# A change to a kernel

A Trainium2 kernel in raw Bass. Each change is traced through the code before it is run; then its result is given, and at the end why.

## The inputs

From the reference program:

~~~python
D_MODEL = 1024
BATCH = 1
SEQ = 512
DEPTH = 1
N_MIXERS = 2
N_META = 16
FOX_HEADS = 16
FOX_HEAD_DIM = D_MODEL // FOX_HEADS
FOX_Q_BLOCK = 128
HGRN_EXPAND = 128
HGRN_HEADS = D_MODEL // HGRN_EXPAND
HGRN_DK = HGRN_EXPAND
HGRN_DV = D_MODEL // HGRN_HEADS
HGRN_CHUNK = 64
FFN_HIDDEN = -(-8 * D_MODEL // (3 * 256)) * 256
N_FOX = (DEPTH + N_MIXERS - 1) // N_MIXERS
N_HGRN = DEPTH // N_MIXERS
EPS = 1e-6
GLA_HEADS = 4
GLA_DK = D_MODEL // 2 // GLA_HEADS
GLA_DV = D_MODEL // GLA_HEADS
GLA_GATE_RANK = 16
GLA_GATE_TAU = 16.0
GLA_CHUNK = 64
GLA_IN = 2 * GLA_HEADS * GLA_DK + GLA_HEADS * GLA_DV + GLA_GATE_RANK + GLA_HEADS * GLA_DV
MLA_HEADS = 8
MLA_NOPE = 128
MLA_ROPE = 64
MLA_V = D_MODEL // MLA_HEADS
MLA_Q_LORA = D_MODEL // 4
MLA_KV_LORA = D_MODEL // 8
MLA_IN = MLA_Q_LORA + MLA_KV_LORA + MLA_ROPE
MLA_SCALE = (MLA_NOPE + MLA_ROPE) ** -0.5
ROPE_THETA = 10000.0
Q_BLOCK = 128
MOE_GROUPS = 8
MOE_PER_GROUP = 8
MOE_EXPERTS = MOE_GROUPS * MOE_PER_GROUP
def setup_inputs(seed=0):
    out = dict(first_inputs(seed))
    for name, value in second_inputs(seed + 1).items():
        if name != "x":
            out[name + "_2"] = value
    return out
def setup_inputs(seed=0):
    import zlib
    import numpy as np
    out = dict(_drawn_inputs(seed))
    spreads = {}
    factors = {'attn_norm': 3.454, 'fox_q_norm': 5.936, 'fox_k_norm': 4.235, 'ffn_norm': 4.125}
    for name, (base, spread) in spreads.items():
        noise = np.random.default_rng([zlib.crc32(name.encode()), seed]).standard_normal(out[name].shape)
        drawn = base * np.exp(spread * noise) if base else spread * noise
        out[name] = __import__('jax').numpy.asarray(drawn.astype(out[name].dtype))
    for name, factor in factors.items():
        out[name] = (out[name] * factor).astype(out[name].dtype)
    return out
~~~

## The kernel

This version passes the check below. Parts that the changes do not touch are left out, as marked.

~~~python
from contextlib import ExitStack
import concourse.bass as bass
from concourse import mybir
F32 = mybir.dt.float32
F32R = mybir.dt.float32r
I32 = mybir.dt.int32
U32 = mybir.dt.uint32
ALU = mybir.AluOpType
ACT = mybir.ActivationFunctionType
AX = mybir.AxisListType.X
P = 128
EPS = 1e-6
NEG = -1e30
W_SLOTS = 2
CK_SLOTS = 4
# ... lines 16 to 19 left out
class Count:
    def __init__(self, eng, sem):
        self.eng, self.sem, self.n = eng, sem, 0
# ... lines 23 to 25 left out
    def wait(self):
        self.eng.wait_ge(self.sem, self.n)
    def link(self, ins):
        self.inc(ins)
        self.wait()
def wait(eng, sem, value):
    if not isinstance(value, int) or value > 0:
        eng.wait_ge(sem, value)
def program(nc, x, meta_tokens, attn_norm, ffn_norm, final_norm, fox_w_in, fox_b_f, fox_q_norm, fox_k_norm,
            fox_w_out, ffn_w_in, ffn_w_out, attn_norm_2, ffn_norm_2, final_norm_2, gla_w_in, gla_w_gate,
            gla_b_gate, gla_out_norm, gla_w_o, moe_w_group, moe_w_expert, moe_w1, moe_w3, moe_w2, out):
    _, SEQ, D = x.shape
    META = meta_tokens.shape[0]
    T = SEQ // P
    KD = D // P
    HEADS = fox_b_f.shape[1]
# ... lines 42 to 46 left out
    GH = 4
    GK = gla_w_gate.shape[2] // GH
    GV = gla_out_norm.shape[1]
    RANK = gla_w_gate.shape[1]
    QK = GH * GK
    CH = 64
    NCH = SEQ // CH
# ... lines 54 to 67 left out
    with ExitStack() as ctx:
        def sb(name, cols, dt=F32):
            return ctx.enter_context(nc.sbuf_tensor(name, [P, cols], dt))
        def sem(name):
            return ctx.enter_context(nc.semaphore(name))
        ps = ctx.enter_context(nc.psum_tensor("ps", [P, 8 * 512], F32))
        def bank(b, n=1):
            return ps[:, b * 512:(b + n) * 512]
# ... lines 76 to 79 left out
        big, bigr = with_halves("big", 16384, 0, 16384)
        xres_t = sb("xres", T * D)
        hT_t, hTr = with_halves("hT", KD * SEQ, 0, KD * SEQ)
        xn_t = sb("xn", T * D)
        mkv = sb("mkv", 2 * D)
        arena, arenar = with_halves("arena", 6144, 0, 6144)
# ... lines 86 to 94 left out
        ident = sb("ident", P)
# ... lines 96 to 117 left out
        hT = wring[:, W_SLOTS * 4096:].rearrange("p (k s) -> p k s", k=KD)
        hTh = [hTr[:, k * SEQ:(k + 1) * SEQ] for k in range(KD)]
        xn = xn_t[:, :].rearrange("p (t d) -> p t d", t=T)
# ... lines 121 to 143 left out
        PTm = [[arena[0:META, 3712 + 2 * CB + (2 * i + e) * P:3712 + 2 * CB + (2 * i + e + 1) * P] for e in range(2)] for i in range(2)]
        gateT = [xn_t[:, p * SEQ:(p + 1) * SEQ] for p in range(PAIRS)]
        scr = [arena[:, 4096:5120], arena[:, 5120:6144]]
        newton = arena[:, 4096:4096 + 9 * HEADS]
        gain_rows = arena[0:NGAIN, 0:P]
        fT = arena[0:HEADS, 1536:1536 + SEQ]
        early_halves = [(arenar[:, a:a + 512], arenar[:, b:b + 512]) for a, b in ((0, 512), (1152, 2176), (3712, 4224))]
        sg = [arena[:, 0:512], arena[:, 512:1024]]
        prod = [arena[:, 1024:1536], arena[:, 1536:2048]]
# ... lines 153 to 155 left out
        hTl_first = [bigr[:, (k // 2) * 4 * D + 3 * D + (k % 2) * SEQ:(k // 2) * 4 * D + 3 * D + (k % 2 + 1) * SEQ] for k in range(KD)]
        hTl_later = [bigr[:, 12288 + k * SEQ:12288 + (k + 1) * SEQ] for k in range(KD)]
        qT = big[:, 0:2048].rearrange("p (h s) -> p h s", h=GH)
        kT = big[:, 2048:4096].rearrange("p (h s) -> p h s", h=GH)
# ... lines 160 to 170 stand in the diff
        s_w = [sem(f"weights_in_{i}") for i in range(W_SLOTS)]
# ... lines 172 to 178 stand in the diff
        s_small = sem("small_in")
        s_first = sem("first_weights_in")
        s_hm = sem("meta_halves_ready")
        s_gz = sem("gain_rows_zeroed")
# ... lines 183 to 226 left out
        s_mH = sem("gate_up_done")
        s_silu = sem("silu_done")
        s_hid = sem("hidden_ready")
        s_x2 = sem("x2_ready")
# ... lines 231 to 237 stand in the diff
        s_gpl = sem("gla_pool_step")
        s_gq = sem("gla_q_decayed")
        s_gr = sem("gla_gate_gained")
        s_reset = sem("chunk_starts_set")
        s_gU = sem("gla_units")
        s_kst = sem("k_state_ready")
        s_atm = sem("attn_masked")
        s_U = sem("state_update_ready")
        s_S2 = sem("state_ready")
        s_in = sem("chunk_out_done")
        s_gss = sem("gla_squares")
        s_go = sem("gla_out_ready")
# ... lines 250 to 287 left out
        tiles, tile_names, tile_at, tile_ready, tile_release = [], [], {}, {}, {}
        slot_count = [0] * W_SLOTS
        chunks, chunk_at = [], {}
        released = []
        n_ck = [0]
        def add_tile(name, cols, parts, release=None, ends=None, hold=None):
            w = len(tiles)
            slot = w % W_SLOTS
            k = max(a + n for a, n, _, _ in parts)
            view = wring[:, slot * 4096:slot * 4096 + k * cols].rearrange("p (k n) -> p k n", k=k)
            slot_count[slot] += 16 * len(parts)
            if release is None:
                chunk_at[name] = len(chunks)
                for c in range(k if cols == 512 else 1):
                    chunks.append((name, c) if cols == 512 else (name, None))
                    if ends is None or c < k - 1 and cols == 512:
                        n_ck[0] += 1
                        released.append((s_ck, n_ck[0]))
                    else:
                        released.append(ends)
                release = hold or (s_lo, len(chunks))
            tile_names.append(name)
            tiles.append((slot, [(view[:, a:a + n, c:c + s.shape[2]], s) for a, n, c, s in parts], release))
            tile_at[name], tile_ready[name], tile_release[name] = view, (s_w[slot], slot_count[slot]), release
        META_EARLY = (("k", 1), ("v", 0), ("v", 1))
        unitsB = []
        for name, j in (("k", 0), ("f", 0), ("k", 1), ("q", 0), ("q", 1), ("g", 0), ("g", 1), ("v", 0), ("v", 1)):
            c0 = {"q": 0, "k": D, "v": 2 * D, "g": 3 * D, "f": 4 * D}[name] + j * 512
            cols = HEADS if name == "f" else 512
            parts = [(0, KD, 0, W0[:, :, c0:c0 + cols])]
# ... lines 318 to 320 left out
            else:
# ... lines 322 to 324 left out
                ends = (s_mB, len(unitsB))
# ... lines 326 to 345 left out
        for f0, f1 in halves:
            for j in range(f0 // 2, f1 // 2):
                add_tile(f"in{j}", 512, [(0, KD, 0, WI[:, :, j * 256:(j + 1) * 256]),
                                         (0, KD, 256, WI[:, :, FH + j * 256:FH + (j + 1) * 256])], ends=(s_mH, 2 * (j + 1)))
            for j in range(2):
                n_out += 4
                out_tiles[f0, j] = []
                for a in range(f0, f1, 8):
                    n = min(8, f1 - a)
                    add_tile(f"out{j}_{a}", 512, [(0, n, 0, W2[:, a:a + n, j * 512:(j + 1) * 512])],
                             ends=(s_mO, n_out) if a + n == f1 else None)
                    out_tiles[f0, j].append((f"out{j}_{a}", a, n))
        ffn_end = len(chunks)
        n_ck[0] -= CK_SLOTS - 1
        unitsG = []
        for name, c0, n in (("a", 2 * QK + D, 1), ("q", 0, 1), ("k", QK, 1), ("v", 2 * QK, 2), ("r", 2 * QK + D + RANK, 2)):
            for j in range(n):
                if name == "a":
                    unitsG.append((name, 0, 0, "D"))
                elif name != "r":
                    for t in range(T):
                        unitsG.append((name, j, t, {"q": "A", "k": "D", "v": "D"}[name]))
# ... lines 368 to 379 stand in the diff
        NR = GROUPS + EXPERTS
        rtw = mkv[:, 0:KD * NR].rearrange("p (k n) -> p k n", k=KD)
        out_done = n_out + 8
        NORMS = [(0, 0)] + [v for t in range(1, T) for v in ((0, t), (1, t - 1))] + [(1, T - 1)]
        def last_together(end):
            for c in range(end - CK_SLOTS, end):
                released[c] = released[end - 1]
        def chunk_views(c):
            name, k = chunks[c]
            src = tile_at[name] if k is None else tile_at[name][:, k, :]
            if 0 <= c - attn_end < len(early_halves):
                return (src,) + early_halves[c - attn_end]
            o = (c % CK_SLOTS) * 1024
# ... lines 393 to 396 left out
        for end in (wo_end, ffn_end, len(chunks)):
            last_together(end)
        def high_half(act, c):
            name, k = chunks[c]
# ... lines 401 to 403 left out
            elif c == 4 or c == chunk_at[name] and name != "k0":
                act.wait_ge(*tile_ready[name])
            if c >= CK_SLOTS:
                act.wait_ge(*released[c - CK_SLOTS])
            if c == attn_end:
                act.wait_ge(s_qkt, 2 * PAIRS + 1)
                act.wait_ge(s_S, NS - T)
                act.wait_ge(s_mx, 2 * (NS - T))
# ... lines 412 to 431 stand in the diff
            s, n = tile_ready[name]
            pe.wait_ge(s, n)
        NS = PAIRS * T
        OB, QB = 6, 7
# ... lines 436 to 446 left out
        at13 = [big[:, 0:4096], big[:, 6144:10240], wring[:, 4096:8192], wring[:, 0:4096], big[:, 12288:16384], hT_t[:, :]]
        at2 = [big[:, 4096:6144], big[:, 10240:12288], wring[:, tail:tail + 2048], wring[:, tail + 2048:tail + 4096],
# ... lines 449 to 499 left out
        def _(sp):
# ... lines 501 to 508 left out
            for w, (slot, dmas, release) in enumerate(tiles):
                name = tile_names[w]
                if name == "g1":
                    sp.wait_ge(s_eD, evacs(unitsB, first_of["cm", 0]))
# ... lines 513 to 529 left out
                if w == W_SLOTS - 1:
                    sp.dma_start(bf[:, :], fox_b_f.to_broadcast([P, HEADS])).then_inc(s_small, 16)
                    sp.dma_start(outn[:, :], gla_out_norm.to_broadcast([P, GV])).then_inc(s_small, 16)
# ... lines 533 to 548 left out
            sp.wait_ge(s_go, GH * T)
# ... lines 550 to 586 left out
        def _(act):
# ... lines 588 to 590 left out
            rows = 0
            for v, n in ((attn_norm, KD), (ffn_norm, KD), (attn_norm_2, KD), (gla_b_gate, GH)):
                act.dma_start(gain_rows[rows:rows + n, :], v[0].rearrange("(k p) -> k p", p=P)).then_inc(s_gin, 16)
                rows += n
            for i, v in enumerate((fox_q_norm, fox_k_norm)):
                for e in range(2):
                    act.dma_start(gain_rows[rows + i:rows + i + 1, e * HD:(e + 1) * HD], v).then_inc(s_gin, 16)
# ... lines 598 to 601 left out
            def squares(n, t, src, rows=P):
                n = squared[0]
                squared[0] += 1
                wait(act, s_ss, n - 1)
                act.activation(scr[n % 2][0:rows, :], src, ACT.Square, accum_out=ss[0:rows, t:t + 1]).then_inc(s_ss, 1)
# ... lines 607 to 613 left out
            def high_halves(first, end, before):
                for c in range(first, end):
                    before(c)
                    high_half(act, c)
# ... lines 618 to 625 left out
            def headsq(n, src, rows=P):
                if n >= 2:
                    act.wait_ge(s_rs, n - 1)
                act.activation(scr[n % 2][0:rows, :], src, ACT.Square).then_inc(s_sqh, 1)
            def proj_out(tile):
                for u, (name, j, t, eng) in enumerate(unitsB):
                    if eng == "A" and (name, j) == tile:
# ... lines 633 to 641 left out
                        else:
                            act.copy(qkvg[:, t, o:o + 512], bank(u % 8)).then_inc(s_eA, 1)
            g_at = chunk_at["g0"]
            def before_chunk(c):
# ... lines 646 to 654 left out
                if n == 0:
                    act.wait_ge(s_eA, evacs(unitsB, first_of["q", 1] + 2))
                    act.wait_ge(s_eD, evacs(unitsB, first_of["q", 1] + 3))
# ... lines 658 to 691 left out
            def pt_out(s):
                i = s % T
                for e in range(2):
# ... lines 695 to 702 left out
                    act.copy(PT[s % 2][e][:, 0:P * (i + 1)], ptbank(e)[:, 0:P * (i + 1)]).then_inc(s_ptA, 1)
            def out_high(p):
                act.wait_ge(s_prod, p + 1)
                act.copy(hTh[p], prod_o).then_inc(s_ohi, 1)
# ... lines 707 to 733 left out
            def silus(c):
                for j in range(FT // 2):
                    if chunk_at[f"in{j}"] + KD - 1 + CK_SLOTS == c:
                        for f in (2 * j, 2 * j + 1):
# ... lines 738 to 740 left out
                            act.activation(sg[f % 2], bank((2 * f) % 8), ACT.Silu).then_inc(s_silu, 1)
            high_halves(wo_end + CK_SLOTS, ffn_end, silus)
# ... lines 743 to 748 left out
            high_halves(ffn_end, ffn_end + CK_SLOTS, lambda c: None)
            tp_out(2, gcols[:, 2 * KD:3 * KD])
            def gla_proj_out(kind):
                for u, (name, j, t, eng) in enumerate(unitsG):
                    if name == kind:
                        act.wait_ge(s_mG, u + 1)
                        if name == "q":
# ... lines 756 to 766 stand in the diff
                act.activation(Ex[0], D1, ACT.Exp, scale=1 / TAU).then_inc(s_gac, 1)
                act.activation(Ex[1], D1, ACT.Exp, scale=-1 / TAU).then_inc(s_gac, 1)
                act.activation(Ex[2], gg[:, h, :], ACT.Exp, scale=1 / TAU).then_inc(s_gac, 1)
                act.activation(Ex[3], D2, ACT.Exp, scale=1 / TAU).then_inc(s_gac, 1)
                act.activation(decay[:, h * NCH:(h + 1) * NCH].rearrange("p (c a) -> p c a", a=1),
                               gg[:, h, :].rearrange("p (c s) -> p c s", c=NCH)[:, :, CH - 1:CH],
                               ACT.Exp, scale=1 / TAU).then_inc(s_gac, 1)
            def before_gla(c):
                c -= ffn_end
# ... lines 776 to 798 stand in the diff
                act.wait_ge(s_res, 29 + t)
                squares(5, t, xres[:, t, :])
            tp_out(4, None)
            act.wait_ge(s_oh, 1)
# ... lines 803 to 806 left out
            def xT_out(b, j):
                act.wait_ge(s_mx1, b + 1)
                wait(act, s_gu, b - 1)
                act.copy(xeT[j % 2].rearrange("p k c -> p (k c)"), bank(j % 2)[:, 0:KD * C]).then_inc(s_mxA, 1)
            def silu(b, j):
                act.wait_ge(s_gu, b + 1)
                wait(act, s_mhid, b - 1)
                act.activation(msg[j % 2][0:C, :], bank(2 + j % 2)[0:C, 0:P], ACT.Silu)
                act.activation(msg[j % 2][G2:G2 + C, :], bank(2 + j % 2)[G2:G2 + C, 0:P], ACT.Silu).then_inc(s_msl, 1)
            def y_out(b, j):
# ... lines 817 to 819 left out
                act.copy(ye[j % 2][:, 0:512], bank(6 + j % 2)[0:C, :]).then_inc(s_myA, 1)
# ... lines 821 to 837 left out
            with act.If(n_over > 0):
                with act.Fori(0, n_over) as i:
                    act.wait_ge(s_mx1, i + (EXPERTS + 1))
                    act.copy(xeT[0].rearrange("p k c -> p (k c)"), bank(0)[:, 0:KD * C]).then_inc(s_mxA, 1)
                    act.wait_ge(s_gu, i + (EXPERTS + 1))
                    act.activation(msg[0][0:C, :], bank(2)[0:C, 0:P], ACT.Silu)
                    act.activation(msg[0][G2:G2 + C, :], bank(2)[G2:G2 + C, 0:P], ACT.Silu).then_inc(s_msl, 1)
                    act.wait_ge(s_my, i + (EXPERTS + 1))
                    act.wait_ge(s_ys[0], i * 16 + 8 * EXPERTS)
                    act.copy(ye[0][:, 0:512], bank(6)[0:C, :]).then_inc(s_myA, 1)
# ... lines 848 to 851 left out
        def _(pe):
# ... lines 853 to 863 left out
            def three(out, lhs, rhs, start, stop):
                pe.matmul(out, lhs[1], rhs[0], start=start, stop=False)
                pe.matmul(out, lhs[0], rhs[1], start=False, stop=False)
                return pe.matmul(out, lhs[0], rhs[0], start=False, stop=stop)
            def chunk(name, k):
                c = chunk_at[name] + (k or 0)
                pe.wait_ge(s_lo, c + 1)
                return chunk_views(c)[1:]
# ... lines 872 to 875 left out
            pe.transpose(bank(6)[:, 0:NGAIN], gain_rows, ident[0:NGAIN, 0:NGAIN]).then_inc(s_gT, 1)
# ... lines 877 to 882 left out
            def free(units, u, sA, sD):
                if u >= 8:
                    v = u - 8
                    pe.wait_ge(sA if units[v][3] == "A" else sD, evacs(units, v))
            def project(units, first, name, j, n, hTl, moving, sA, sD, done):
                mine = [u for u, v in enumerate(units) if v[:2] == (name, j) and v[2] < T]
                tile = ("g" if n else "") + f"{name}{j}"
                for k in range(KD):
# ... lines 891 to 903 left out
                    if k < KD - 1:
                        last.then_inc(s_ck, 1)
# ... lines 906 to 933 left out
            def forget_by_token():
                u = first_of["ft", 0]
                pe.wait_ge(s_eD, evacs(unitsB, u - 1))
# ... lines 937 to 953 left out
            def decay_rows():
# ... lines 955 to 961 left out
                pe.transpose(bank((u + 1) % 8)[0:HEADS, 0:META], ncc[0:META, T * HEADS:(T + 1) * HEADS],
                             ident[0:META, 0:META]).then_inc(s_mB, 1)
            def meta_keys():
                pe.wait_ge(s_kam, 1)
                pe.wait_ge(s_eA, evacs(unitsB, unit_of["v", 0, T - 2]))
                pe.wait_ge(s_eD, evacs(unitsB, unit_of["v", 0, T - 1]))
# ... lines 968 to 1009 left out
            def pv(s):
# ... lines 1011 to 1015 left out
                for j in range(-1, i + 1):
                    for e in range(2):
                        h = 2 * p + e
                        o = bank(OB)[e * HD:(e + 1) * HD, i * P:(i + 1) * P]
                        if j < 0:
                            last = pe.matmul(o, mkv[0:META, D + h * HD:D + (h + 1) * HD], PTm[s % 2][e], start=True, stop=False,
                                             skip_group_check=True)
# ... lines 1023 to 1037 left out
            def banks_free(units, sA, sD):
                pe.wait_ge(sA, sum(v[3] == "A" for v in units))
                pe.wait_ge(sD, sum(v[3] == "D" for v in units))
# ... lines 1041 to 1056 left out
            def output_sums(group, items, banks_ready, done=None, together=False):
                n = len(items)
                body = items[:n - CK_SLOTS] if together else items
                for i, (name, k, x, ready) in enumerate(body):
# ... lines 1061 to 1068 left out
                    if i < n - 1:
                        last.then_inc(s_ck, 1)
# ... lines 1071 to 1085 left out
            for j in range(2):
                output_sums(j, [(f"wo{j}", k, (hTh[k], hTl_first[k]), lambda k=k: pe.wait_ge(s_olo, k + 1)) for k in range(KD)],
# ... lines 1088 to 1094 left out
            for f0, f1 in halves:
                for i in range(f0 // 2, f1 // 2):
                    for k in range(KD):
# ... lines 1098 to 1112 left out
                        if k < KD - 1:
                            last.then_inc(s_ck, 1)
# ... lines 1115 to 1120 left out
            w = chunk("ga0", None)
            for k in range(KD):
                halves_ready(2, k)
                last = three(bank(0)[0:RANK, :], tuple(v[:, k, :] for v in w), (hTh[k], hTl_later[k]), k == 0, k == KD - 1)
            last.then_inc(s_mG, 1)
            project(unitsG, False, "q", 0, 3, hTl_later, False, s_gA, s_gD, s_mG)
            for u, (name, j, t, eng) in enumerate(unitsG):
                if name == "z":
                    free(unitsG, u, s_gA, s_gD)
                    pe.wait_ge(s_gD, 1)
                    pe.matmul(bank(u % 8), wgate[0:RANK, t * P:(t + 1) * P], alrT[0:RANK, :], start=True, stop=True).then_inc(s_mG, 1)
# ... lines 1132 to 1186 stand in the diff
            pe.wait_ge(s_rtw, 32)
            w = rtw
            for k in range(KD):
                if k % 2:
# ... lines 1191 to 1193 left out
                last = pe.matmul(bank(0)[0:NR, :], w[:, k, :], hT[:, k, :], start=(k == 0), stop=(k == KD - 1))
            last.then_inc(s_rt, 1)
            pe.wait_ge(s_lgT, 1)
            for t in range(T):
                last = pe.transpose(bank(1)[:, t * NR:(t + 1) * NR], lgT[:, t * P:(t + 1) * P], ident[0:NR, 0:NR])
# ... lines 1199 to 1216 left out
            def A(b, j, n):
                pe.wait_ge(s_xe[j % X_SLOTS], n)
                wait(pe, s_mxA, b - 1)
# ... lines 1220 to 1228 left out
            def B(b, j, n_w):
                pe.wait_ge(s_e13[j], n_w)
                pe.wait_ge(s_mxA, b + 1)
                wait(pe, s_mhid, b - 1)
# ... lines 1233 to 1239 left out
            def Ct(b, j):
                pe.wait_ge(s_mhid, b + 1)
                wait(pe, s_mhTe, b)
# ... lines 1243 to 1250 left out
            def Dy(b, j, n_w):
                pe.wait_ge(s_mhTe, b + 1)
                pe.wait_ge(s_e2[j], n_w)
                wait(pe, s_myA, b - 1)
                wait(pe, s_myD, b - 1)
# ... lines 1256 to 1293 left out
        def _(dve):
            me = Count(dve, s_dve)
            roots = Count(dve, s_ms)
            def rms_scale(dst, src, n):
                roots.inc(dve.tensor_scalar(dst, src, 1.0 / n, EPS, ALU.mult, ALU.add))
                dve.wait_ge(s_pw, roots.n)
            def tp_out(n, gain):
                for k in range(KD):
                    dve.wait_ge(s_tpA, KD * n + k + 1)
                    lo = (hTl_later if n else hTl_first)[k]
                    if gain is not None:
                        dve.scalar_tensor_tensor(out=lo, in0=bank(k), scalar=gain[:, k:k + 1], in1=hTh[k], op0=ALU.mult,
# ... lines 1306 to 1314 stand in the diff
                dve.tensor_scalar(xn[:, t, :], xres[:, t, :], rstd[:, t:t + 1], None, ALU.mult).then_inc(s_xn, 1)
            dve.memset(gain_rows, 1.0).then_inc(s_gz, 1)
            dve.memset(zf[:, :], 0.0).then_inc(s_gz, 1)
            me.link(dve.memset(ssq[:, :], 1.0))
            def root_of(v, mean):
                roots.inc(dve.tensor_scalar(v, mean, 1.0 / D, EPS, ALU.mult, ALU.add))
# ... lines 1321 to 1323 left out
            def scaled_tile(t):
                dve.wait_ge(s_pw, t + 2)
                dve.tensor_scalar(xn[:, t, :], xres[:, t, :], rstd[:, t:t + 1], None, ALU.mult).then_inc(s_xn, 1)
# ... lines 1327 to 1350 left out
            for u, (name, j, t, eng) in enumerate(unitsB):
# ... lines 1352 to 1357 left out
                elif name == "ft":
                    dve.wait_ge(s_small, 16 * 3)
                    dve.tensor_tensor(zf[0:META, T * H:], b[0:META, T * H:(T + 1) * H], bf[0:META, :], ALU.add)
                    dve.tensor_tensor(zf[:, 0:T * H].rearrange("p (t h) -> p t h", t=T), b[:, 0:T * H].rearrange("p (t h) -> p t h", t=T),
                                      bf[:, :].unsqueeze(1).to_broadcast([P, T, H]), ALU.add).then_inc(s_eD, 1)
                    dve.wait_ge(s_eD, evacs(unitsB, u))
# ... lines 1364 to 1366 left out
                elif name == "c":
# ... lines 1368 to 1371 left out
                    dve.wait_ge(s_eD, evacs(unitsB, u))
# ... lines 1373 to 1381 left out
                if (name, j, t) == ("q", 1, T - 1):
                    for n in range(9):
                        rows = P if n < 8 else META
                        dve.wait_ge(s_sqh, n + 1)
                        dve.tensor_reduce(ssq[0:rows, n * H:(n + 1) * H], scr[n % 2][0:rows, :].rearrange("p (h d) -> p h d", h=H),
                                          AX, ALU.add).then_inc(s_rs, 1)
                    dve.wait_ge(s_rs, 9)
                    dve.tensor_scalar(ssq[:, :], ssq[:, :], 1.0 / HD, EPS, ALU.mult, ALU.add).then_inc(s_rs, 1)
# ... lines 1390 to 1395 left out
            def rowmax(s):
# ... lines 1397 to 1405 left out
                for m, (a, b) in enumerate(cuts):
# ... lines 1407 to 1423 left out
                    if not last:
                        me.wait()
# ... lines 1426 to 1446 left out
            def residual(base, norm, swap=0):
                for j in range(2):
                    for t in range(T):
                        dve.wait_ge(s_mO, base + j * T + t + 1)
                        d = xres[:, t, j * 512:(j + 1) * 512]
                        dve.tensor_tensor(d, d, bank(4 * (j ^ swap) + t), ALU.add).then_inc(s_res, 1)
# ... lines 1453 to 1456 left out
            def norm_tile(n_ss, n_res):
                def norm(t):
# ... lines 1459 to 1461 left out
                    dve.tensor_scalar(xn[:, t, :], xres[:, t, :], rstd[:, t:t + 1], None, ALU.mult).then_inc(s_xn, 1)
# ... lines 1463 to 1465 left out
            def hidden_values(f0, f1):
                for f in range(f0, f1):
                    dve.wait_ge(s_silu, f + 1)
                    wait(dve, s_act, f - 1)
# ... lines 1470 to 1473 left out
            def second_input(t):
                dve.wait_ge(s_row, 16)
                dve.wait_ge(s_res, 16 + T + t + 1)
                dve.wait_ge(s_ss, 10 + NORMS.index((0, t)))
# ... lines 1478 to 1488 left out
            def gla_proj_out(kind, jj):
                for u, (name, j, t, eng) in enumerate(unitsG):
                    if (name, j) != (kind, jj):
                        continue
                    dve.wait_ge(s_mG, u + 1)
                    b = bank(u % 8)
                    if name == "a":
                        dve.tensor_copy(alrT[0:RANK, :], b[0:RANK, :]).then_inc(s_gD, 1)
                    elif name == "k":
                        dve.tensor_copy(kT[:, t, :], b).then_inc(s_gD, 1)
                    else:
                        dve.tensor_copy(gv[:, t, j * 512:(j + 1) * 512], b).then_inc(s_gD, 1)
            def logs(h):
                if h:
                    dve.wait_ge(s_gac, 7 * h)
                dve.scalar_tensor_tensor(out=tmp1, in0=gz[:, h, :], scalar=-1.0, in1=gz[:, h, :], op0=ALU.mult, op1=ALU.min).then_inc(s_gdv, 1)
                dve.wait_ge(s_gac, 7 * h + 2)
                me.link(dve.scalar_tensor_tensor(out=gz[:, h, :], in0=gz[:, h, :], scalar=0.0, in1=tmp1, op0=ALU.min, op1=ALU.subtract))
                me.link(dve.tensor_tensor_scan(gg[:, h, :], reset[:, :], gz[:, h, :], 0.0, ALU.mult, ALU.add))
                g3 = gg[:, h, :].rearrange("p (c s) -> p c s", c=NCH)
                dve.tensor_tensor(D1.rearrange("p (c s) -> p c s", c=NCH), g3, g3[:, :, CH // 2:CH // 2 + 1].to_broadcast([P, NCH, CH]),
                                  ALU.subtract).then_inc(s_gdv, 1)
                dve.tensor_tensor(D2.rearrange("p (c s) -> p c s", c=NCH), g3[:, :, CH - 1:CH].to_broadcast([P, NCH, CH]), g3,
                                  ALU.subtract).then_inc(s_gdv, 1)
            def decayed_q(h):
                dve.wait_ge(s_gac, 7 * h + 7)
                dve.tensor_tensor(qiT[:, h, :], qT[:, h, :], Ex[2], ALU.mult).then_inc(s_gq, 1)
            gla_proj_out("a", 0)
            zl = max(u for u, v in enumerate(unitsG) if v[0] == "z")
            dve.wait_ge(s_gA, evacs(unitsG, zl))
            dve.wait_ge(s_reset, 1)
            logs(0)
            decayed_q(0)
            gla_proj_out("k", 0)
# ... lines 1523 to 1538 stand in the diff
                rms_scale(ssg[:, 32 + t * GH:32 + (t + 1) * GH], ssg[:, t * GH:(t + 1) * GH], GV)
                dve.wait_ge(s_gr, t + 1)
                for h in range(GH):
                    n = t * GH + h
                    dve.scalar_tensor_tensor(out=xn[:, t, h * GV:(h + 1) * GV], in0=obank(h, t),
                                             scalar=ssg[:, 32 + n:33 + n], in1=gr[:, t, h * GV:(h + 1) * GV],
                                             op0=ALU.mult, op1=ALU.mult).then_inc(s_go, 1)
# ... lines 1546 to 1554 stand in the diff
                            dve.tensor_copy(St[:, h, 1, :], u).then_inc(s_S2, 1)
                        else:
# ... lines 1557 to 1565 stand in the diff
                dve.wait_ge(s_res, 24 + T + t + 1)
                dve.wait_ge(s_ss, 17 + t + 1)
                rms_scale(rstd[:, t:t + 1], ss[:, t:t + 1], D)
                dve.scalar_tensor_tensor(out=xn[:, t, :], in0=xres[:, t, :], scalar=rstd[:, t:t + 1], in1=gainrow[:, :],
                                         op0=ALU.mult, op1=ALU.mult).then_inc(s_hnrow, 1)
            residual(24, moe_input)
            for k in range(1, KD, 2):
                dve.wait_ge(s_tp, KD * 4 + 1 + k + 1)
                dve.tensor_copy(hT[:, k, :], bank(k)).then_inc(s_tpD, 1)
# ... lines 1575 to 1578 left out
            def blocks_before(dst, v, less):
                me.link(dve.tensor_scalar(dst, v, 1.0 / C, 0.5 / C - 0.5 - less / C, ALU.mult, ALU.add))
                me.link(dve.tensor_scalar(dst, dst, 1.5 * 2 ** 23, None, ALU.add))
                me.link(dve.tensor_scalar(dst, dst, -1.5 * 2 ** 23, None, ALU.add))
# ... lines 1583 to 1589 left out
            me.wait()
            for t in range(T):
                me.inc(dve.max_index(gi_u[:, t * 8:t * 8 + 8], gm8[:, t, :], lg[:, t, 0:GROUPS]))
            me.wait()
# ... lines 1594 to 1600 left out
            me.wait()
# ... lines 1602 to 1604 left out
            me.wait()
# ... lines 1606 to 1609 left out
            dve.tensor_tensor(ohs, oh[0], oh[1], ALU.add).then_inc(s_oh, 1)
# ... lines 1611 to 1629 left out
            me.wait()
# ... lines 1631 to 1640 left out
            me.wait()
# ... lines 1642 to 1658 left out
            me.wait()
# ... lines 1660 to 1664 left out
            def hid(b, j):
                dve.wait_ge(s_msl, b + 1)
                wait(dve, s_mhT, b - 1)
# ... lines 1668 to 1678 left out
            def hT_out(b, j):
                dve.wait_ge(s_mhT, b + 1)
                wait(dve, s_my, b - 1)
# ... lines 1682 to 1716 left out
            for t in range(T):
# ... lines 1718 to 1722 left out
                dve.scalar_tensor_tensor(out=xres[:, t, :], in0=yv[:, 1, t, :], scalar=gates[:, T + t:T + t + 1], in1=xres[:, t, :],
                                         op0=ALU.mult, op1=ALU.add).then_inc(s_x2, 1)
# ... lines 1725 to 1729 left out
        def _(pool):
# ... lines 1731 to 1738 left out
            me.wait()
# ... lines 1740 to 1750 left out
            me.wait()
            me.inc(pool.memset(gmask[0:CH, CH:P], 0.0))
            me.wait()
# ... lines 1754 to 1763 left out
            def low_halves(first, end):
                for c in range(first, end):
                    low_half(pool, c)
# ... lines 1767 to 1786 left out
            def out_low(p):
                pool.wait_ge(s_ohi, p + 1)
                pool.tensor_tensor(hTl_first[p], prod_o, hTh[p], ALU.subtract).then_inc(s_olo, 1)
# ... lines 1790 to 1807 left out
            low_halves(attn_end, attn_end + len(early_halves))
            out_low(PAIRS - 1)
            low_halves(attn_end + len(early_halves), wo_end)
            row_roots()
            low_halves(wo_end, ffn_end)
            for _, t in NORMS:
                root(rstd[:, t:t + 1])
            low_halves(ffn_end, ffn_end + CK_SLOTS)
            pool.wait_ge(s_x2, T)
            pool.dma_start(gainrow[:, :], ffn_norm_2.to_broadcast([P, D])).then_inc(s_row2, 16)
            pool.wait_ge(s_tp, KD * 3 + 1)
# ... lines 1819 to 1825 stand in the diff
                    pool.wait_ge(s_gD, evacs(unitsG, kl))
                pool.wait_ge(s_gac, 7 * h + 7)
                me.link(pool.tensor_tensor(ksT[:, h, :], kT[:, h, :], Ex[3], ALU.mult))
# ... lines 1829 to 1840 stand in the diff
                pool.dma_start(hn_dram[t * P:(t + 1) * P, :], xn[:, t, :]).then_inc(s_hnd, 16)
            pool.dma_start(gainrow[:, :], final_norm_2.rearrange("(a n) -> a n", a=1).to_broadcast([P, D])).then_inc(s_row2, 16)
            pool.wait_ge(s_tp, KD * 4 + 1)
            small = dict(base=0, allow_small_or_imprecise_dtypes=True)
# ... lines 1845 to 1851 left out
            pool.tensor_scalar(ovc, ovc, 0.5, None, ALU.add).then_inc(s_cst, 1)
# ... lines 1853 to 1859 left out
            def gather(b, j, n):
                x, j = j % X_SLOTS, j % E_SLOTS
                wait(pool, s_mx1, b + 1 - X_SLOTS)
# ... lines 1863 to 1925 left out
            for t in range(T):
                for k in range(2):
                    o = (k * T + t) * D
                    pool.dma_start(big[:, o:o + D], y_dram[k * SEQ + t * P:k * SEQ + (t + 1) * P, :]).then_inc(s_yl[t], 16)
# ... lines 1930 to 1949 left out
~~~

## The check

Each version is built for the chip and then run in the instruction-level simulator with its race detector on. The run must end, and the outputs must be finite and agree with the reference within bounds. A version can fail by a data race, a semaphore race, a deadlock, NaN or inf, wrong values, a read of memory that it has not written, or a refusal by the build. The simulator fills memory that was never written with NaN and refuses most reads of bytes that still belong to an earlier tile.

## Change 1, to the kernel above

~~~diff
--- before.py
+++ after.py
@@ -160,11 +160,10 @@
         gz = big[:, 4096:6144].rearrange("p (h s) -> p h s", h=GH)
         gg = big[:, 6144:8192].rearrange("p (h s) -> p h s", h=GH)
         gv = big[:, 8192:12288].rearrange("p (t n) -> p t n", t=T)
-        gr = big[:, 12288:16384].rearrange("p (t n) -> p t n", t=T)
+        gr = xn
         qiT, ksT = gz, gg
         kst = mkv[:, :].rearrange("p (h t d) -> p h t d", h=GH, t=T)
-        tmp1 = arena[:, 0:512]
-        D1, D2 = arena[:, 1024:1536], arena[:, 1536:2048]
+        tmp1, D1, D2 = (arena[:, 4096 + 512 * i:4608 + 512 * i] for i in range(3))
         Ex = [arena[:, 2048 + 512 * i:2560 + 512 * i] for i in range(4)]
         atm = arena[:, 0:2048].rearrange("p (h t s) -> p h t s", h=GH, t=T)
         St = arena[:, 4096:6144].rearrange("p (h b v) -> p h b v", h=GH, b=2)
@@ -172,7 +171,6 @@
         s_hi = sem("chunk_high_half")
         s_lo = sem("chunk_low_half")
         s_ck = sem("chunk_used")
-        s_hf = sem("halves_summed")
         s_act = sem("hidden_split")
         s_x = [sem(f"x_in_{t}") for t in range(T)]
         s_meta = sem("meta_in")
@@ -231,7 +229,6 @@
         s_mG = sem("gla_proj_done")
         s_gA = sem("gla_proj_out_act")
         s_gD = sem("gla_proj_out_dve")
-        s_mr = sem("gla_gate_done")
         s_er = sem("gla_gate_silu")
         s_gdv = sem("gla_dve_step")
         s_gac = sem("gla_act_step")
@@ -368,12 +365,12 @@
                 cols = RANK if name == "a" else 512
                 parts = [(0, KD, 0, WG[:, :, c0 + j * 512:c0 + j * 512 + cols])]
                 if name == "r":
-                    add_tile(f"g{name}{j}", cols, parts, release=(s_mr, 2 * T - 1 + j))
-                else:
-                    add_tile(f"g{name}{j}", cols, parts, ends=(s_mG, len(unitsG)))
+                    unitsG += [("r", j, t, "R") for t in range(T)]
+                add_tile(f"g{name}{j}", cols, parts, ends=(s_mG, len(unitsG)))
                 if name == "q":
                     unitsG += [("z", 0, h, "A") for h in range(GH)]
         gla_end = len(chunks)
+        first_r = len(unitsG) - 2 * T
         for j in range(2):
             add_tile(f"gwo{j}", 512, [(0, KD, 0, WGO[:, :, j * 512:(j + 1) * 512])],
                      ends=(s_mO, n_out + 4 * (j + 1)))
@@ -412,20 +409,33 @@
             if c == attn_end + len(early_halves):
                 act.wait_ge(s_pv, NS)
                 act.wait_ge(s_mx, 2 * NS)
-            if c == gla_end:
-                act.wait_ge(s_mr, 2 * T)
             act.copy(hi, src).then_inc(s_hi, 1)
         def low_half(pool, c):
             src, hi, lo = chunk_views(c)
             pool.wait_ge(s_hi, c + 1)
             pool.tensor_tensor(lo, src, hi, ALU.subtract).then_inc(s_lo, 1)
-        F_ACT = [2 * KD - 1, 2 * KD + 5, 3 * KD + 1, 3 * KD + 5]
-        F_POOL = [2 * KD + 4, 3 * KD, 3 * KD + 4]
+        F_LOG = [15, 20, 25, 30]
+        F_EXP = [17, 22, 27, 32]
+        F_POOL = [20, 25, 30, 35]
+        HEAD_AT = [(0, 1), (0, 4), (0, 6), (1, 1)]
+        RB = [5, 6, 7, 0]
         def obank(h, t):
-            b = (t % 2) * 2 + h // 2
+            b = (1, 2, 3, 0)[(t % 2) * 2 + h // 2]
             return bank(b)[:, (h % 2) * GV:(h % 2 + 1) * GV]
         def ubank(h, c):
-            return bank(4 + h // 2)[:, (h % 2) * GV:(h % 2 + 1) * GV]
+            return bank(4 + c % 2 * 2 + h // 2)[:, (h % 2) * GV:(h % 2 + 1) * GV]
+        def units_done(h, c):
+            t = c // 2
+            n = 2 if t < T - 1 else 1
+            return t * 2 * GH + (h + 1) * n if n == 1 else t * 2 * GH + 2 * h + c % 2 + 1
+        def read_done(h, c):
+            if c == 0:
+                return h + 1
+            if c == NCH - 1:
+                return c * GH + h + 1
+            return GH + (c - 1) // 2 * 2 * GH + 2 * h + (c - 1) % 2 + 1
+        def headbank(h):
+            return 1 + h % 2 * 2
         def evacs(units, u):
             return sum(v[3] == units[u][3] for v in units[:u + 1])
         def tile_wait(pe, name):
@@ -756,11 +766,12 @@
                             act.activation(qT[:, t, :], bank(u % 8), ACT.Copy, scale=float(GK) ** -0.5).then_inc(s_gA, 1)
                         else:
                             act.activation(gz[:, t, :], bank(u % 8), ACT.Identity, bias=bgate[:, t:t + 1]).then_inc(s_gA, 1)
-            def factors(h):
+            def log_of_gate(h):
                 act.wait_ge(s_gdv, 3 * h + 1)
                 act.activation(tmp1, tmp1, ACT.Exp).then_inc(s_gac, 1)
                 act.wait_ge(s_gac, 7 * h + 1)
                 act.activation(tmp1, tmp1, ACT.Ln, bias=1.0).then_inc(s_gac, 1)
+            def factors(h):
                 act.wait_ge(s_gdv, 3 * h + 3)
                 if h >= 1:
                     act.wait_ge(s_gpl, h)
@@ -776,23 +787,29 @@
                 if c == KD + CK_SLOTS:
                     gla_proj_out("q")
                     gla_proj_out("z")
-                if c in F_ACT:
-                    factors(F_ACT.index(c))
-            high_halves(ffn_end + CK_SLOTS, gla_end, before_gla)
-            for h in range(GH):
-                act.wait_ge(s_gU, 2 * h + 1)
-                act.copy(kst[:, h, :, :], bank(h).rearrange("p (t d) -> p t d", t=T)).then_inc(s_kst, 1)
+                if c in F_LOG:
+                    log_of_gate(F_LOG.index(c))
+                if c in F_EXP:
+                    factors(F_EXP.index(c))
+                for h, (j, k) in enumerate(HEAD_AT):
+                    if c == chunk_at[f"gr{j}"] - ffn_end + k + CK_SLOTS:
+                        act.wait_ge(s_gU, 2 * h + 1)
+                        act.copy(kst[:, h, :, :], bank(headbank(h)).rearrange("p (t d) -> p t d", t=T)).then_inc(s_kst, 1)
+                for j in range(2):
+                    if c == chunk_at[f"gr{j}"] - ffn_end + KD - 1 + CK_SLOTS:
+                        gate_out(j)
+            def gate_out(j):
+                for t in range(T):
+                    act.wait_ge(s_mG, first_r + j * T + t + 1)
+                    act.activation(gr[:, t, j * 512:(j + 1) * 512], bank(RB[t]), ACT.Silu).then_inc(s_er, 1)
+            high_halves(ffn_end + CK_SLOTS, gla_end + CK_SLOTS, before_gla)
             for t in range(T):
-                for j in range(2):
-                    act.wait_ge(s_mr, 2 * t + j + 1)
-                    act.activation(gr[:, t, j * 512:(j + 1) * 512], bank(6 + j), ACT.Silu).then_inc(s_er, 1)
                 for h in range(GH):
-                    act.wait_ge(s_in, (2 * t + 2) * GH)
+                    act.wait_ge(s_in, read_done(h | 1, 2 * t + 1))
                     n = t * GH + h
                     wait(act, s_gss, n - 1)
                     act.activation(arena[:, 2048 + (n % 2) * GV:2048 + (n % 2 + 1) * GV], obank(h, t), ACT.Square,
                                    accum_out=ssg[:, n:n + 1]).then_inc(s_gss, 1)
-            high_halves(gla_end, gla_end + CK_SLOTS, lambda c: None)
             tp_out(3, None)
             high_halves(gla_end + CK_SLOTS, len(chunks), lambda c: None)
             for t in range(T):
@@ -1132,55 +1149,71 @@
             project(unitsG, False, "k", 0, 3, hTl_later, False, s_gA, s_gD, s_mG)
             for j in range(2):
                 project(unitsG, False, "v", j, 3, hTl_later, True, s_gA, s_gD, s_mG)
-            banks_free(unitsG, s_gA, s_gD)
-            for h in range(GH):
+            def head_units(h):
                 pe.wait_ge(s_gpl, h + 1)
+                if h < 2:
+                    banks_free(unitsG, s_gA, s_gD)
+                else:
+                    pe.wait_ge(s_kst, h - 1)
+                    pe.wait_ge(s_atm, h - 1)
                 for t in range(T):
-                    last = pe.transpose(bank(h)[:, t * P:(t + 1) * P], ksT[:, h, t * P:(t + 1) * P], ident[:, :])
+                    last = pe.transpose(bank(headbank(h))[:, t * P:(t + 1) * P], ksT[:, h, t * P:(t + 1) * P], ident[:, :])
                 last.then_inc(s_gU, 1)
                 for t in range(T):
-                    last = pe.matmul(bank(4 + h)[:, t * P:(t + 1) * P], kT[:, h, t * P:(t + 1) * P], qT[:, h, t * P:(t + 1) * P],
+                    last = pe.matmul(bank(headbank(h) + 1)[:, t * P:(t + 1) * P], kT[:, h, t * P:(t + 1) * P], qT[:, h, t * P:(t + 1) * P],
                                      start=True, stop=True)
                 last.then_inc(s_gU, 1)
-            def gate_products(i):
-                return min(2 * T * KD, 2 * i + min(i, 8))
+            for j in range(2):
+                for k in range(KD):
+                    w = chunk(f"gr{j}", k)
+                    for t in range(T):
+                        if k == 0 and j == 0:
+                            pe.wait_ge(s_gD, evacs(unitsG, max(u for u, v in enumerate(unitsG) if v[:3] == ("v", 0, t))))
+                        elif k == 0:
+                            pe.wait_ge(s_er, t + 1)
+                        last = three(bank(RB[t]), (hTh[k][:, t * P:(t + 1) * P], hTl_later[k][:, t * P:(t + 1) * P]), w, k == 0, k == KD - 1)
+                        if k == KD - 1:
+                            last.then_inc(s_mG, 1)
+                    if k < KD - 1:
+                        last.then_inc(s_ck, 1)
+                    if (j, k) in HEAD_AT:
+                        head_units(HEAD_AT.index((j, k)))
+            def state_updates(t):
+                for h in range(GH):
+                    for c in (2 * t, 2 * t + 1):
+                        if c < NCH - 1:
+                            if c >= 2:
+                                pe.wait_ge(s_S2, (c - 2) * GH + (h | 1) + 1)
+                            rows = slice(c % 2 * CH, (c % 2 + 1) * CH)
+                            pe.matmul(ubank(h, c), kst[rows, h, t, :], gv[rows, t, h * GV:(h + 1) * GV],
+                                      start=True, stop=True).then_inc(s_U, 1)
+            def in_tile(t):
+                for h in range(GH):
+                    if t >= 2:
+                        pe.wait_ge(s_go, (t - 2) * GH + (h | 1) + 1)
+                    last = pe.matmul(obank(h, t), atm[:, h, t, :], gv[:, t, h * GV:(h + 1) * GV], start=(h % 2 == 0), stop=False,
+                                     skip_group_check=True)
+                    if t == 0:
+                        last.then_inc(s_in, 1)
+            def from_states(cs):
+                for h in range(GH):
+                    for c in cs:
+                        rows = slice(c % 2 * CH, (c % 2 + 1) * CH)
+                        pe.wait_ge(s_S2, (c - 1) * GH + h + 1)
+                        pe.matmul(obank(h, c // 2)[rows, :], qiT[:, h, c * CH:(c + 1) * CH], St[:, h, c % 2, :],
+                                  start=False, stop=(c % 2 == 1), skip_group_check=True).then_inc(s_in, 1)
             pe.wait_ge(s_kst, GH)
             pe.wait_ge(s_gq, GH)
             pe.wait_ge(s_atm, GH)
-            for c in range(NCH):
-                t, r = divmod(c, 2)
-                rows = slice(r * CH, (r + 1) * CH)
-                for h in range(GH):
-                    if c < NCH - 1:
-                        if c >= 1:
-                            pe.wait_ge(s_S2, (c - 1) * GH + (h | 1) + 1)
-                        pe.matmul(ubank(h, c), kst[rows, h, t, :],
-                                  gv[rows, t, h * GV:(h + 1) * GV], start=True, stop=True).then_inc(s_U, 1)
-                    o = obank(h, t)
-                    if r == 0:
-                        if t >= 2:
-                            pe.wait_ge(s_go, (t - 2) * GH + (h | 1) + 1)
-                        last = pe.matmul(o, atm[:, h, t, :], gv[:, t, h * GV:(h + 1) * GV], start=(h % 2 == 0), stop=False,
-                                         skip_group_check=True)
-                    if c:
-                        pe.wait_ge(s_S2, (c - 1) * GH + h + 1)
-                        last = pe.matmul(o[rows, :], qiT[:, h, c * CH:(c + 1) * CH], St[:, h, c % 2, :],
-                                         start=False, stop=(r == 1), skip_group_check=True)
-                    last.then_inc(s_in, 1)
-                    i = c * GH + h
-                    for n in range(gate_products(i), gate_products(i + 1)):
-                        u, k = divmod(n, KD)
-                        tr, jr = divmod(u, 2)
-                        if n in (0, KD):
-                            tile_wait(pe, f"gr{jr}")
-                        if k == 0:
-                            wait(pe, s_er, u - 1)
-                        if u == 0:
-                            pe.wait_ge(s_hf, k + 1)
-                        last = pe.matmul(bank(6 + jr), hT[:, k, tr * P:(tr + 1) * P], tile_at[f"gr{jr}"][:, k, :],
-                                         start=(k == 0), stop=(k == KD - 1))
-                        if k == KD - 1:
-                            last.then_inc(s_mr, 1)
+            pe.wait_ge(s_er, T + 3)
+            for t in range(T):
+                state_updates(t)
+                if t == 1:
+                    pe.wait_ge(s_er, 2 * T)
+                in_tile(t)
+                if t:
+                    from_states((2 * t - 1, 2 * t))
+            from_states((NCH - 1,))
             transposes(3, lambda t: (s_go, GH * T))
             out_projection(3, "gwo")
             transposes(4, lambda t: (s_hnrow, t + 1), 32)
@@ -1306,9 +1339,6 @@
                                                  op1=ALU.subtract).then_inc(s_tpD, 1)
                     else:
                         dve.tensor_tensor(lo, bank(k), hTh[k], ALU.subtract).then_inc(s_tpD, 1)
-            def whole_hT(lows, which=range(KD)):
-                for k in which:
-                    dve.tensor_tensor(hT[:, k, :], hTh[k], lows[k], ALU.add).then_inc(s_hf, 1)
             def normed_tile(t, n_ss):
                 dve.wait_ge(s_ss, n_ss)
                 rms_scale(rstd[:, t:t + 1], ss[:, t:t + 1], D)
@@ -1523,16 +1553,14 @@
             logs(1)
             decayed_q(1)
             logs(2)
+            gla_proj_out("v", 0)
             decayed_q(2)
-            gla_proj_out("v", 0)
             logs(3)
+            gla_proj_out("v", 1)
             decayed_q(3)
-            gla_proj_out("v", 1)
-            whole_hT(hTl_later)
-            dve.wait_ge(s_gpl, GH)
             for h in range(GH):
                 dve.wait_ge(s_gU, 2 * h + 2)
-                dve.tensor_tensor(atm[:, h, :, :], bank(4 + h).rearrange("p (t s) -> p t s", t=T),
+                dve.tensor_tensor(atm[:, h, :, :], bank(headbank(h) + 1).rearrange("p (t s) -> p t s", t=T),
                                   gmask[:, :].unsqueeze(1).to_broadcast([P, T, P]), ALU.mult).then_inc(s_atm, 1)
             def gla_out(t):
                 dve.wait_ge(s_gss, (t + 1) * GH)
@@ -1546,9 +1574,9 @@
             for c in range(NCH):
                 if c < NCH - 1:
                     for h in range(GH):
-                        dve.wait_ge(s_U, c * GH + (h | 1) + 1)
+                        dve.wait_ge(s_U, units_done(h | 1, c))
                         if c >= 1:
-                            dve.wait_ge(s_in, (c - 1) * GH + h + 1)
+                            dve.wait_ge(s_in, read_done(h, c - 1))
                             dve.wait_ge(s_S2, (c - 1) * GH + h + 1)
                         u = ubank(h, c)
                         if c == 0:
@@ -1557,9 +1585,10 @@
                             dve.scalar_tensor_tensor(out=St[:, h, (c + 1) % 2, :], in0=St[:, h, c % 2, :],
                                                      scalar=decay[:, h * NCH + c:h * NCH + c + 1], in1=u,
                                                      op0=ALU.mult, op1=ALU.add).then_inc(s_S2, 1)
-                if c >= 3 and c % 2 == 1:
-                    gla_out(c // 2 - 1)
-            gla_out(T - 1)
+                if c >= 4 and c % 2 == 0:
+                    gla_out(c // 2 - 2)
+            for t in (T - 2, T - 1):
+                gla_out(t)
             tp_out(3, None)
             def moe_input(t):
                 dve.wait_ge(s_row2, 16)
@@ -1819,7 +1848,7 @@
             me.link(pool.memset(reset[:, :], 1.0))
             pool.memset(reset[:, :].rearrange("p (c s) -> p c s", c=NCH)[:, :, 0:1], 0.0).then_inc(s_reset, 1)
             kl = max(u for u, v in enumerate(unitsG) if v[0] == "k")
-            ends = [ffn_end + c for c in F_POOL] + [gla_end]
+            ends = [ffn_end + c for c in F_POOL]
             for h in range(GH):
                 low_halves(ends[h - 1] if h else ffn_end + CK_SLOTS, ends[h])
                 if h == 0:
@@ -1829,12 +1858,13 @@
                 pool.wait_ge(s_gq, h + 1)
                 pool.tensor_tensor(qT[:, h, :], qT[:, h, :], Ex[0], ALU.mult)
                 pool.tensor_tensor(kT[:, h, :], kT[:, h, :], Ex[1], ALU.mult).then_inc(s_gpl, 1)
+            low_halves(ends[-1], gla_end + CK_SLOTS)
             for t in range(T):
-                pool.wait_ge(s_er, 2 * t + 2)
+                pool.wait_ge(s_er, T + t + 1)
                 v = gr[:, t, :].rearrange("p (h n) -> p h n", h=GH)
                 pool.tensor_tensor(v, v, outn[:, :].unsqueeze(1).to_broadcast([P, GH, GV]), ALU.mult).then_inc(s_gr, 1)
                 root(ssg[:, 32 + t * GH:32 + (t + 1) * GH])
-            low_halves(gla_end, len(chunks))
+            low_halves(gla_end + CK_SLOTS, len(chunks))
             row_roots()
             for t in range(T):
                 pool.wait_ge(s_hnrow, t + 1)
~~~

### Trace

1. The hunks, in order.
- `gr` becomes `xn`. `tmp1, D1, D2` move to arena columns 4096:5632.
- `s_hf` and `s_mr` go.
- `gr0`/`gr1` become chunked tiles with eight "R" units, and `first_r` is new.
- The `c == gla_end` wait on `s_mr` goes. The F tables, `HEAD_AT`, `RB`, `obank`, `ubank`, `units_done`, `read_done` and `headbank` are new or changed.
- ACT: `factors` is split in two. The `kst` copies and `gate_out` move into `before_gla`.
- PE: the `gr` products use three-pass halves with `head_units` between them. The state loop becomes `state_updates`, `in_tile` and `from_states`.
- DVE: `whole_hT` and the `s_gpl` wait go, the `v` evacuations move, the `s_U`/`s_in` thresholds change, and `gla_out` is placed differently.
- Pool: `ends` and the `low_halves` bounds change, and `s_er` is waited at T + t + 1.

2. Unit counts, with T=4 and GH=4. The units are a:0, q:1..4, z:5..8, k:9..12, v:13..20, r:21..28. So `first_r` = 29-8 = 21. The `gr` tiles end at `s_mG` 25 and 29, and PE increments once per unit, 29 in all. For k<7 `last.then_inc(s_ck, 1)` matches `n_ck[0] += 1`. The counts agree.

3. Chunks relative to `ffn_end`: ga 0, gq 1..8, gk 9..16, gv 17..32, gr0 33..40, gr1 41..48, gwo 49..64. Can ACT wait for a product whose chunk it has not yet made? The `kst` copies fall at c = 38, 41, 43 and 46, while their `head_units` follow chunks 34, 37, 39 and 42. `gate_out(0)` is at 44 and needs chunk 40; `gate_out(1)` is at 52 and needs chunk 48. The range ends at `gla_end + CK_SLOTS` = 53, so 52 is reached. ACT is always ahead of PE's need.

4. Gate steps. `log_of_gate(1)` at c=20 needs `s_gdv` 4. DVE reaches it after the `k` evacuation, which needs chunk 16, and Pool has made lows through 19. `factors(1)` at 22 needs `s_gpl` 1, given after low 19. `log_of_gate(3)` at 30 needs `logs(3)`, which follows `gla_proj_out("v", 0)` and so chunk 24; Pool reached it with `ends[1]` = 25. Pool's h=3 step needs `s_gq` 4, after the v1 evacuation and chunk 32, and its lows run through 34. No cycle here.

5. Does the removed `dve.wait_ge(s_gpl, GH)` expose `atm`? `atm` is arena 0:2048, and the scratch it used to overlap is now at 4096:5632. `St` covers that range, but its first write follows `s_U`, which follows `pe.wait_ge(s_kst, GH)`, hence `s_gU` 7, `s_gpl` 4 and `s_gac` 28. Closed.

6. PSUM banks. v0 sits in banks 5,6,7,0 and v1 in 1..4. `RB` = 5,6,7,0 waits for each v0 evacuation. `head_units(0)` and `(1)` wait on `banks_free`; 2 and 3 wait on `s_kst` and `s_atm` at h-1, which covers both readers of the reused pair. In the state phase `s_er` 7 frees banks 5,6,7, and `s_er` 8 is waited before `in_tile(1)`, whose heads 2 and 3 use bank 0. No two engines are left unordered on a bank.

7. `gr = xn`: ACT first writes after `s_mG` 22, behind PE's transposes of the old `xn`. `gla_out` then overwrites each `gr` slice with itself as `in1`, element for element. The halves in `big[12288:]` stay intact for the `gr` products, which is what the move needs.

8. `s_U` values. `state_updates(0)` issues h0c0, h0c1, h1c0, h1c1, and so on, so the pair for c=0 is complete at 3, as `units_done(1,0)` gives. For t=3 only c=6 exists, giving 24+h+1. The totals stay 28 for `s_U` and 4+8+8+8+4 = 32 for `s_in`.

9. `s_in` values, first trips. `in_tile(0)` gives 1..4. At t=1 `in_tile(1)` gives nothing and `from_states((1, 2))` gives 5..12. DVE step c=2 waits for `read_done(h,1)` = 5+2h and step 3 for 6+2h. `state_updates(1)` needs only steps 0 and 1. These trips proceed through DVE step 3.

10. PE at t=2. `state_updates(2)` waits for steps 2 and 3 of `s_S2`, which arrive. Next comes `in_tile(2)`, whose h=0 trip waits `pe.wait_ge(s_go, (t - 2) * GH + (h | 1) + 1)` = 2. Only afterwards does `from_states((3, 4))` raise `s_in` past 12.

11. Who gives `s_go` 2? Only `gla_out(0)` on DVE. Its place is `if c >= 4 and c % 2 == 0: gla_out(c // 2 - 2)`, so it runs at c=4, after that trip's state updates. The c=4 trip, h=0, first waits `dve.wait_ge(s_in, read_done(h, c - 1))`, with `read_done(0,3)` = 4 + 1·8 + 0 + 0 + 1 = 13.

12. Can `s_in` reach 13 otherwise? Its value is 12 after t=1. `in_tile` increments only for t == 0. The thirteenth increment is h=0, c=3 in `from_states((3, 4))`, behind `in_tile(2)` in PE's program. So PE holds for `s_go` 2 before it can give `s_in` 13, and DVE holds for `s_in` 13 before it can give `s_go` 2. The old loop called `gla_out(0)` at the end of c=3, before the c=4 waits, so that edge did not exist. Each engine runs its own instruction stream in order past its waits, as the Trainium skill's "Trainium Architecture — The Big Picture" describes engines joined only by semaphores. TensorE's early weight load does not carry a matmul past its wait.

13. Could ACT or Pool break the cycle? ACT's squares for t=0 need `read_done(h | 1, 1)`, at most 5+6 = 11, which is available, so `s_gss` reaches 4. Pool gives `s_gr` 1 and then its root waits for DVE's `rms_scale`. Neither raises `s_go` or `s_in`.

14. Weighing. Counts, chunk order, banks and scratch moves all close on printed lines. The cycle in steps 10 to 12 is certain on every schedule, and no race was found ahead of it. The forecast is a hang in the state recurrence, PE at `in_tile(2)` and DVE at its c=4 trip.

Verdict before the run: it deadlocks (chance of passing: 3 in 100).

### Result

The version deadlocked.

~~~text
DeadlockException: Deadlock detected!
simulate(): machine quiescent with 52 timeline(s) still parked — deadlock:
  core 0 I-10486: parked on SemWait { wait: SyncWait { sync_type: semaphore, id: 122, ant_name: Some("mean_square_ready"), wait_mode: sem_ge_imm, wait_value: Some(18), wait_reg: None }, receive_overhead_ns: 35 }
  core 0 I-1709: parked on SemWait { wait: SyncWait { sync_type: semaphore, id: 179, ant_name: Some("chunk_out_done"), wait_mode: sem_ge_imm, wait_value: Some(15), wait_reg: None }, receive_overhead_ns: 4 }
  core 0 I-180: parked on SemWait { wait: SyncWait { sync_type: semaphore, id: 181, ant_name: Some("gla_out_ready"), wait_mode: sem_ge_imm, wait_value: Some(16), wait_reg: None }, receive_overhead_ns: 0 }
[cut]
~~~

## Trying a fix

Steps 10 to 12 found this fault. `chunk_out_done` 15 is ACT's square for t=1, `read_done(1, 3)`; `gla_out_ready` 16 fits SP's printed wait; `mean_square_ready` 18 fits Pool's root. The list is cut. As a cure, `gla_out(0)` and `gla_out(1)` can precede the c=4 and c=6 trips.

~~~diff
--- before.py
+++ after.py
@@ -1586,6 +1586,6 @@
                                                      scalar=decay[:, h * NCH + c:h * NCH + c + 1], in1=u,
                                                      op0=ALU.mult, op1=ALU.add).then_inc(s_S2, 1)
-                if c >= 4 and c % 2 == 0:
-                    gla_out(c // 2 - 2)
+                if c >= 3 and c % 2 == 1 and c < NCH - 1:
+                    gla_out(c // 2 - 1)
             for t in (T - 2, T - 1):
                 gla_out(t)
~~~

At c=3 `gla_out(0)` needs squares that wait for `s_in` 11 at most, and 12 is there. At c=5 `gla_out(1)` needs 19, and `from_states((3, 4))` gives 20. Both then free `in_tile(2)` and `in_tile(3)`. The bound on c leaves tiles 2 and 3 to the final loop, so `s_go` still ends at 16. The risk is a fault after the recurrence or a race over a left-out buffer, which the hang hid; it looks moderate. Chance of passing: 86 in 100.

The patched version passed the check.

The pass confirms that `gla_out(0)` and `gla_out(1)`, placed ahead of the c=4 and c=6 waits, cure the cycle; the patched version was not run on a chip. Linking `mean_square_ready` to Pool's root was likely only, since `root` is left out. DVE no longer issues those state updates before the output tile. PE could instead issue the chunk 3 part of `from_states` before `in_tile(2)` and the chunk 5 part before `in_tile(3)`, with `read_done` recounted; this was not tried.

## Why change 1 failed

The rule comes from the code, with the account of separate instruction streams joined by semaphores in the Trainium skill's "Trainium Architecture — The Big Picture": a step that another engine waits for must not stand behind a wait that only that engine can later satisfy. Before the change, `if c >= 3 and c % 2 == 1` put `gla_out(0)` and `gla_out(1)` ahead of the next trip's waits. A chip would hang too (not run).

The trace in hindsight. The forecast of a hang was right, and steps 10 to 12 decided it. Step 11 is wrong in one detail: the first wait of the c=4 trip is `dve.wait_ge(s_U, units_done(h | 1, c))`, at 19 for h=0, which `state_updates(2)` satisfies before `in_tile(2)`; the wait for `s_in` 13 is the second. Step 13's claim about Pool's root rests on a left-out definition; the parked wait fits it but does not prove it. The patched version keeps the chunk order, the counts and the moved scratch of steps 2 to 8, and its pass shows that they hold together under this check; no run tested any of those hunks alone.

To carry over. When a consumer step is moved later in one engine's loop, compare every wait that now precedes it with what the other engines must receive from that step, directly or through one another, before they can satisfy that wait.
